# A change to a kernel

A Trainium2 kernel in raw Bass. Each change is traced through the code before it is run; then its result is given, and at the end why.

## The inputs

From the reference program:

~~~python
D_MODEL = 1024
BATCH = 1
SEQ = 2048
DEPTH = 1
CHUNK = 64
Q_BLOCK = 128
A_HEADS = 4
A_DH = D_MODEL // 16
B_HEADS = 8
B_DH = D_MODEL // 16
IDX_HEADS = 16
IDX_DH = 64
TOPK_MAX = 256
D_FF = 4 * D_MODEL
EPS = 1e-6
D_MIX = A_HEADS * 2 * A_DH + B_HEADS * B_DH
IN_SIZES = (A_HEADS * 2 * A_DH, A_HEADS * 2 * A_DH, A_HEADS * 2 * A_DH,
            B_HEADS * B_DH, B_DH, B_DH,
            IDX_HEADS * IDX_DH, IDX_DH, IDX_HEADS)
N_IN = sum(IN_SIZES)
kernel_name = "hybrid_diffattn_dsa_adaln_block"
_drawn_inputs = setup_inputs
def setup_inputs(seed: int = 0) -> dict:
    key = jax.random.key(seed)
    ks = jax.random.split(key, 16)
    nrm = jax.random.normal
    f32 = jnp.float32
    return {
        "x": nrm(ks[0], (BATCH, SEQ, D_MODEL), f32),
        "c": nrm(ks[1], (BATCH, D_MODEL), f32),
        "norm1_g": 1.0 + 0.02 * nrm(ks[2], (DEPTH, D_MODEL), f32),
        "norm2_g": 1.0 + 0.02 * nrm(ks[3], (DEPTH, D_MODEL), f32),
        "w_ada": nrm(ks[4], (DEPTH, D_MODEL, 6 * D_MODEL), f32) * D_MODEL ** -0.5,
        "b_ada": 0.02 * nrm(ks[5], (DEPTH, 6 * D_MODEL), f32),
        "w_in": nrm(ks[6], (DEPTH, D_MODEL, N_IN), f32) * D_MODEL ** -0.5,
        "lam_q1": 0.1 * nrm(ks[7], (DEPTH, A_DH), f32),
        "lam_k1": 0.1 * nrm(ks[8], (DEPTH, A_DH), f32),
        "lam_q2": 0.1 * nrm(ks[9], (DEPTH, A_DH), f32),
        "lam_k2": 0.1 * nrm(ks[10], (DEPTH, A_DH), f32),
        "subln_g": 1.0 + 0.02 * nrm(ks[11], (DEPTH, 2 * A_DH), f32),
        "w_out": nrm(ks[12], (DEPTH, D_MIX, D_MODEL), f32) * D_MIX ** -0.5,
        "w_ff1": nrm(ks[13], (DEPTH, D_MODEL, D_FF), f32) * D_MODEL ** -0.5,
        "w_ff2": nrm(ks[14], (DEPTH, D_FF, D_MODEL), f32) * D_FF ** -0.5,
        "final_g": 1.0 + 0.02 * nrm(ks[15], (D_MODEL,), f32),
    }
def setup_inputs(seed=0):
    import zlib
    import numpy as np
    out = dict(_drawn_inputs(seed))
    spreads = {}
    factors = {'norm2_g': 10.555,
     'lam_q1': 37.576,
     'lam_k1': 59.432,
     'lam_q2': 33.307,
     'lam_k2': 53.107,
     'subln_g': 7.725,
     'final_g': 7.947}
    for name, (base, spread) in spreads.items():
        noise = np.random.default_rng([zlib.crc32(name.encode()), seed]).standard_normal(out[name].shape)
        drawn = base * np.exp(spread * noise) if base else spread * noise
        out[name] = __import__('jax').numpy.asarray(drawn.astype(out[name].dtype))
    for name, factor in factors.items():
        out[name] = (out[name] * factor).astype(out[name].dtype)
    return out
~~~

## The kernel

This version passes the check below. Parts that the changes do not touch are left out, as marked.

~~~python
import math
from contextlib import ExitStack
import concourse.bass as bass
from concourse import mybir
F32 = mybir.dt.float32
F32R = mybir.dt.float32r
I32 = mybir.dt.int32
U8 = mybir.dt.uint8
I8 = mybir.dt.int8
ALU = mybir.AluOpType
ACT = mybir.ActivationFunctionType
AX = mybir.AxisListType
P = 128
SEQ = 2048
DM = 1024
KT = DM // P
FF = 4 * DM
NB = SEQ // P
GT = 512
NG = SEQ // GT
DH = 64
A_HEADS, B_HEADS, I_HEADS = 4, 8, 16
N_IN = 3280
CT = (N_IN + P - 1) // P
LAST_COLS = N_IN - (CT - 1) * P
R_AQ, R_AK, R_AV, R_BQ, R_BK, R_BV, R_IQ, R_IK, R_IW = 0, 512, 1024, 1536, 2048, 2112, 2176, 3200, 3264
TOPK = min(256, SEQ // 4)
EPS = 1e-6
LAM_INIT = 0.8 - 0.6 * math.exp(0.0)
BIG = 1e30
SLOPE_A = [2.0 ** (-8.0 * (h + 1) / A_HEADS) for h in range(A_HEADS)]
SLOPE_B = [2.0 ** (-8.0 * (h + 1) / B_HEADS) for h in range(B_HEADS)]
# ... lines 33 to 35 left out
SCH = 1024
QU = 3
TR = 3
PT = 3
LATENCY, SLACK = 0.1, 0.3
EARLY, LEAD = 0.3, -1.5
INDEX_TILES = list(range(R_IQ // P, CT))
SPLIT = 12
def bc(ap, n=P):
    return ap.partition_broadcast(n)
class Scratch:
    def __init__(self, nc):
# ... lines 48 to 51 left out
        self.gates = t("gates", [2, DM])
        self.mix = t("mix", [SEQ, DM])
        self.av = t("av", [A_HEADS * 2 * DH, SEQ])
        self.masks = nc.dram_tensor("dram_masks", [NB, P, SEQ], U8, kind="Internal").ap()
        self.ranks = t("ranks", [NB - SPLIT, P, SEQ])
        self.x1 = t("x1", [SEQ, DM])
        self.h2 = t("h2", [SEQ, DM])
        self.aop = t("aop", [7, FF // 2, SEQ // 2])
        self.w2_sums = t("w2_sums", [2, FF // 2, DM // 2])
class Keep:
    def __init__(self, nc, ctx):
        def sb(name, shape, dt=F32):
            return ctx.enter_context(nc.sbuf_tensor(name, shape, dt))
# ... lines 65 to 195 stand in the diff
    order += [(i, g) for i in range(EARLY, NI) for g in range(NG)]
    through = [1 + max(n for n, (i, _) in enumerate(order) if i == tile) for tile in range(NI)]
    with ExitStack() as ctx:
        def sb(name, shape, dt=F32):
# ... lines 200 to 206 stand in the diff
        u = sb("u", [P, 2, GT])
        w_raw = sb("w_raw", [P, KT, P])
        w_hi = sb("w_hi", [P, WS, KT, P], F32R)
        w_lo = sb("w_lo", [P, WS, KT, P], F32R)
        ev_hi = sb("ev_hi", [P, EV, GT], F32R)
# ... lines 212 to 218 stand in the diff
        s_std = sem("s_std")
        s_rstd = sem("s_rstd")
        s_xn = sem("s_x_normed")
        s_tp = sem("s_x_transposed")
# ... lines 223 to 225 left out
        s_w = sem("s_w_in")
        s_whi = sem("s_w_hi")
        s_wlo = sem("s_w_lo")
        s_mm = sem("s_products")
        s_ehi = sem("s_evac_hi")
# ... lines 231 to 259 stand in the diff
                    act.wait_ge(s_w, 16 * (i + 1))
                    if i >= WS:
                        act.wait_ge(s_mm, through[i - WS])
                    nc.scalar.activation(w_hi[:, i % WS], w_raw[:], ACT.Copy).then_inc(s_whi, 1)
                def evac(n):
                    act.wait_ge(s_mm, n + 1)
                    if n >= EV:
# ... lines 267 to 282 stand in the diff
                    nc.scalar.activation(rstd[:, cols], rstd[:, cols], ACT.Sqrt).then_inc(s_std, 1)
                def first_parts(g):
                    for k in range(KT):
                        if g and k == KT // 2:
# ... lines 287 to 292 stand in the diff
                first_parts(0)
                for g in range(1, NG):
                    norms(g)
                    evac(2 * g - 2)
                    first_parts(g)
                split_w(EARLY)
                for n in range(EARLY * NG - 2, len(order)):
                    evac(n)
                    i, g = order[n]
                    if i >= EARLY and g == 0 and i + 1 < NI:
                        split_w(i + 1)
            @block.vector
            def _(dve):
                def split_w(i):
                    dve.wait_ge(s_whi, i + 1)
                    nc.vector.tensor_tensor(w_lo[:, i % WS], w_raw[:], w_hi[:, i % WS].bitcast(F32),
                                            ALU.subtract).then_inc(s_wlo, 1)
# ... lines 310 to 320 stand in the diff
                    nc.vector.tensor_scalar(rstd[:, cols], ss[:, cols], 1.0 / DM, EPS, ALU.mult, ALU.add).then_inc(s_var, 1)
                    dve.wait_ge(s_std, g + 1)
# ... lines 323 to 329 stand in the diff
                        n = g * KT + k
                        if g and k == KT // 2:
                            evac(2 * g - 1)
                        if k < KT:
# ... lines 334 to 337 left out
                            nc.vector.tensor_scalar(u[:, k % 2, :], tps[:, k % 4, :], keep.cols[:, 0, k:k + 1],
                                                    keep.cols[:, 1, k:k + 1], ALU.mult, ALU.add).then_inc(s_u, 1)
                        if k:
# ... lines 341 to 349 stand in the diff
                    evac(2 * g - 2)
                    activations(g)
                split_w(EARLY)
                dve.wait_ge(s_sc, 2)
                for n in range(EARLY * NG - 2, len(order)):
                    evac(n)
# ... lines 356 to 370 stand in the diff
                def turn(g, part):
                    pe.wait_ge(s_xn, TG * (g + 1))
                    for k in range(part * KT // 2, (part + 1) * KT // 2):
                        n = g * KT + k
                        if n >= 4:
# ... lines 376 to 387 stand in the diff
                        if g + 1 < NG:
                            turn(g + 1, i)
                    else:
                        pe.wait_ge(s_wlo, i + 1)
                        unit(n, i, g)
REST_TILES = list(range(INDEX_TILES[0]))
FULL_TILES = range(R_AV // P, R_AV // P + 4)
IQU = 2
class Step:
    def __init__(self, kind, engine, cost, key, after=(), **fields):
        self.kind, self.engine, self.cost, self.key = kind, engine, cost, key
        self.after, self.end, self.of = list(after), None, None
        self.block, self.k, self.head, self.c = (fields.get(x) for x in ("block", "k", "head", "c"))
        self.width, self.unit, self.r, self.on_act = (fields.get(x) for x in ("width", "unit", "r", "on_act"))
        self.n, self.tile, self.g, self.part = (fields.get(x) for x in ("n", "tile", "g", "part"))
        self.chunks, self.last, self.marks, self.n_lo = fields.get("chunks"), fields.get("last"), None, None
def indexing_streams():
# ... lines 405 to 409 left out
    for k, b in enumerate(range(2, NB)):
# ... lines 411 to 429 left out
        last = put(chain, Step("start", "DVE", 2.2 + 1.1 * size, k + 1, [add], block=b, k=k, n=n))
        for r in range(TOPK_ROUNDS):
            on_act = r % 8 != 7
            where = k + 1 + 0.5 * r / TOPK_ROUNDS
            last = put(chain, Step("count", "ACT" if on_act else "DVE", (0.5 if on_act else 0.2) + (0.86 if on_act else 1.08) * size,
                                   where, [last], block=b, k=k, r=r, on_act=on_act))
            last = put(chain, Step("judge", "DVE", 0.4, where, [last], block=b, k=k, r=r, on_act=on_act,
                                   last=(r + 1) % 8 == 7))
# ... lines 438 to 440 left out
    for i, tile in enumerate(REST_TILES):
        before = [units[4 * (i - 1) - 1]] if i >= 2 else []
        split = put("split", Step("split", "ACT", 1.05, 100 + i - 1.5, before, tile=tile, n=i))
        lo = put("lo", Step("lo", "DVE", 1.25, 100 + i - 1.5, [split], tile=tile, n=i))
        for g in range(NG):
# ... lines 446 to 448 left out
            for k in range(KT):
                mm = put("mm", Step("mm", "PE", 0.68, where + k / 40, [lo] + ([units[m - 4].of] if m >= 4 else []),
# ... lines 451 to 460 left out
def indexing_plan():
    streams = indexing_streams()
    plan, at = [], {name: 0 for name in streams}
# ... lines 464 to 467 left out
        after = list(job.after)
# ... lines 469 to 494 left out
        _, name, job, begin = best
# ... lines 496 to 508 left out
def indexing(nc, keep, scr, w_in, ht_hi, ht_lo):
    w_view = w_in[0].rearrange("(k p) e -> p k e", p=P)
# ... lines 511 to 518 left out
    with ExitStack() as ctx:
        def sb(name, shape, dt=F32):
            return ctx.enter_context(nc.sbuf_tensor(name, shape, dt))
        def sem(name):
            return ctx.enter_context(nc.semaphore(name))
# ... lines 524 to 535 left out
        ev_hi = sb("r_ev_hi", [P, 2, GT], F32R)
        ev_lo = sb("r_ev_lo", [P, 2, GT], F32R)
        scale = sb("r_scale", [P, len(REST_TILES)])
        steps = sb("steps", [P, 2, TOPK_ROUNDS])
        tk = sb("tk", [P, 2, 8])
        sps = ctx.enter_context(nc.psum_tensor("isps", [P, 2, SCH], F32))
        ps = ctx.enter_context(nc.psum_tensor("r_ps", [P, 4, GT], F32))
        s_k = sem("s_ki_in")
        s_iwt = sem("s_iw_in")
        s_id = sem("s_ident_r")
# ... lines 546 to 550 left out
        s_acc = sem("s_index_summed")
# ... lines 552 to 556 left out
        s_v = sem("s_dve_chain2")
        s_w = sem("s_rest_w_in")
        s_whi = sem("s_rest_w_hi")
        s_wlo = sem("s_rest_w_lo")
        s_mm = sem("s_rest_products")
        s_ehi = sem("s_rest_evac_hi")
        s_elo = sem("s_rest_evac_lo")
        s_st = [sem(f"s_rest_stored{n}") for n in range(2)]
        s_sc = sem("s_rest_scales")
        TK_NT, TK_N, TK_G, TK_R, TK_LO, TK_HI, TK_NEED, TK_T = range(8)
        with nc.Block() as block:
            @block.sync
            def _(sp):
                def load_unit(n):
                    b, head, _ = units[n]
                    if n >= IQU:
                        sp.wait_ge(s_qk, units[n - IQU][2])
                    row = R_IQ + head * DH
                    for dst, src in ((q_hi, scr.proj_hi), (q_lo, scr.proj_lo)):
                        view = src[row:row + 2 * DH, b * P:(b + 1) * P].rearrange("(m p) q -> p m q", p=DH)
                        for r in range(2):
                            sp.dma_start(dst[r * DH:(r + 1) * DH, n % IQU].bitcast(F32), view).then_inc(s_q[n % IQU], 16)
                load_unit(0)
                for r, src in enumerate((scr.proj_hi, scr.proj_lo)):
                    sp.dma_start(ki[r * DH:(r + 1) * DH].bitcast(F32), src[R_IK:R_IK + DH, :]).then_inc(s_k, 16)
                for dst, src in ((w_hi, scr.proj_hi), (w_lo, scr.proj_lo)):
                    sp.dma_start(dst[0:I_HEADS].rearrange("h s k c -> h (s k c)").bitcast(F32),
                                 src[R_IW:R_IW + I_HEADS, :]).then_inc(s_iwt, 16)
                for n in range(1, len(units)):
                    load_unit(n)
            @block.gpsimd
            def _(pool):
                def load_w(i):
                    tile = REST_TILES[i]
                    if i:
                        pool.wait_ge(s_wlo, i)
                    pool.dma_start(w_raw[:], w_view[:, :, tile * P:(tile + 1) * P]).then_inc(s_w, 16)
# ... lines 594 to 713 left out
                def then(ins):
                    step[0] += 1
                    ins.then_inc(s_v, 1)
                    dve.wait_ge(s_v, step[0])
# ... lines 718 to 812 left out
    TG = GT // P
    with ExitStack() as ctx:
        def sb(name, shape, dt=F32):
            return ctx.enter_context(nc.sbuf_tensor(name, shape, dt))
        def sem(name):
            return ctx.enter_context(nc.semaphore(name))
# ... lines 819 to 821 left out
        ps = ctx.enter_context(nc.psum_tensor("v_psum", [P, 4, GT], F32))
        ps2 = ctx.enter_context(nc.psum_tensor("w_psum", [P, 4, GT], F32))
        s_in = [sem(f"s_v_in{n}") for n in range(2)]
        s_id = sem("s_ident_r")
        s_mm = sem("s_v_mm")
# ... lines 827 to 830 left out
            def _(sp):
                for g in range(NG):
                    if g >= 2:
                        sp.wait_ge(s_mm, (g - 1) * TG)
                    tok = slice(g * GT, (g + 1) * GT)
                    sp.dma_start(av[:, g % 2], scr.av[:, tok].rearrange("(c p) t -> p c t", p=P)).then_inc(s_in[g % 2], 16)
                    for part, src in enumerate((scr.proj_hi, scr.proj_lo)):
                        sp.dma_start(bv[:, g % 2, part].bitcast(F32), src[R_BV:R_BV + DH, tok]).then_inc(s_in[g % 2], 16)
            @block.scalar
            def _(act):
                nc.scalar.activation(ident_r[:], keep.ident[0:DH, 0:DH], ACT.Copy).then_inc(s_id, 1)
                for n in range(NB):
                    act.wait_ge(s_mm, n + 1)
                    nc.scalar.activation(va[:, n, :], ps[:, n % 4, :], ACT.Copy).then_inc(s_va, 1)
            @block.vector
            def _(dve):
                for n in range(NB):
                    dve.wait_ge(s_mm, n + 1)
                    nc.vector.tensor_copy(vb[:, n, :], ps2[:, n % 4, 0:DH]).then_inc(s_vb, 1)
            @block.tensor
            def _(pe):
                pe.wait_ge(s_id, 1)
                for n in range(NB):
                    g, t = n // TG, n % TG
                    if t == 0:
                        pe.wait_ge(s_in[g % 2], 48 * (g // 2 + 1))
                    if n >= 4:
                        pe.wait_ge(s_va, n - 3)
                        pe.wait_ge(s_vb, n - 3)
                    tok = slice(t * P, (t + 1) * P)
                    for c in range(4):
                        nc.tensor.transpose(ps[:, n % 4, c * P:(c + 1) * P], av[:, g % 2, c, tok], keep.ident[:])
                    for part in range(2):
                        mm = nc.tensor.matmul(ps2[:, n % 4, 0:DH], bv[:, g % 2, part, tok], ident_r[:],
                                              start=part == 0, stop=part == 1)
                    mm.then_inc(s_mm, 1)
# ... lines 867 to 870 left out
        def sb(name, shape, dt=F32):
            return ctx.enter_context(nc.sbuf_tensor(name, shape, dt))
        def sem(name):
            return ctx.enter_context(nc.semaphore(name))
        def there(tile, least=0):
            return not isinstance(tile, int) or least <= tile < NB
        def steps(eng, step, weights=None):
# ... lines 878 to 890 left out
        gcol = sb("gcol", [P, 2])
# ... lines 892 to 896 left out
        junk = sb("junk2", [P, DM])
# ... lines 898 to 904 left out
        s_c = sem("s_const_in")
        s_gc = sem("s_head_gains")
        s_g1 = sem("s_gate_in")
        s_w = [sem(f"s_wo_in{n}") for n in range(2)]
        s_wh = sem("s_wo_hi")
        s_wl = sem("s_wo_lo")
        s_in = [sem(f"s_mix_in{n}") for n in range(2)]
# ... lines 912 to 971 left out
            def _(act):
                def weights():
                    for k in range(KT):
                        act.wait_ge(s_w[k // 4], 64)
                        nc.scalar.activation(wo_hi[:, k, :], wo_raw[:, k, :], ACT.Copy).then_inc(s_wh, 1)
                act.wait_ge(s_gc, 1)
                def step(t, slot):
                    other = 1 - slot
                    if there(t + 1):
                        act.wait_ge(s_mt, t + 2)
                        if there(t - 1):
                            act.wait_ge(s_o, t)
                        nc.scalar.activation(mt_hi[:, other, 0:4], mps[:, 0:512].rearrange("p (k t) -> p k t", k=4),
                                             ACT.Copy, scale=gcol[:, 1:2])
                        nc.scalar.activation(mt_hi[:, other, 4:KT], mps[:, 512:DM].rearrange("p (k t) -> p k t", k=4),
                                             ACT.Copy).then_inc(s_mh, 1)
                    if there(t - 1):
                        act.wait_ge(s_x1, t)
                        nc.scalar.activation(junk[:], x1[:, other], ACT.Square, accum_out=ss[:, 0:1]).then_inc(s_ss, 1)
                        act.wait_ge(s_var, t)
                        nc.scalar.activation(ss[:, 2:3], ss[:, 1:2], ACT.Sqrt).then_inc(s_std, 1)
                    if there(t + 2):
                        act.wait_ge(s_hs, t + 3)
                        for h in range(4):
                            q = nc.scalar.activation(junk[:, h * P:(h + 1) * P], mix[:, slot, h * P:(h + 1) * P],
                                                     ACT.Square, scale=st[:, 1, h:h + 1], accum_out=st[:, 4, h:h + 1])
                        q.then_inc(s_sq, 1)
                        act.wait_ge(s_q, t + 3)
                        nc.scalar.activation(st[:, 6:8, :], st[:, 4:6, :], ACT.Sqrt).then_inc(s_r, 1)
                steps(act, step, weights)
# ... lines 1002 to 1015 left out
                    def then(ins):
                        n[0] += 1
                        ins.then_inc(s_vm, 1)
                        dve.wait_ge(s_vm, (t + 2) * HEAD_OPS + n[0])
# ... lines 1020 to 1123 left out
    KH = KT // 2
# ... lines 1125 to 1132 left out
        def sb(name, shape, dt=F32):
            return ctx.enter_context(nc.sbuf_tensor(name, shape, dt))
        def sem(name):
            return ctx.enter_context(nc.semaphore(name))
# ... lines 1137 to 1162 left out
        ps = ctx.enter_context(nc.psum_tensor("m_ps", [P, 8, GT], F32))
# ... lines 1164 to 1607 left out
                def then(ins):
                    step[0] += 1
                    ins.then_inc(c_ts, 1)
                    dve.wait_ge(c_ts, step[0])
# ... lines 1612 to 1784 left out
    def __init__(self, kind, engine, cost, key, group=None, after=(), score=None, **fields):
        self.kind, self.engine, self.cost, self.key, self.group = kind, engine, cost, key, group
        self.after, self.score, self.end = list(after), score, None
        self.n = self.relu = self.turn = self.read = self.marks = self.n_unit = None
        self.what, self.block, self.head = fields.get("what"), fields.get("block"), fields.get("head")
        self.m, self.c, self.chunks = fields.get("m"), fields.get("c"), fields.get("chunks")
        self.width, self.last, self.unit = fields.get("width"), fields.get("last"), fields.get("unit")
# ... lines 1792 to 1797 left out
        self.block, self.g, self.n, self.sparse, self.heads, self.tiles = block, g, n, g >= 2, [], block + 1
# ... lines 1799 to 1815 left out
    kept, last = {}, None
    for i in range(SPLIT, NB):
        length, size, where = P * (i + 1), P * (i + 1) / SCH, 6 * i - 18.0
        last = add("fetch", Job("fetch", "Q", 5.0, where, None, [last] if last else [], block=i, length=length))
        last = add("search", Job("start", "DVE", 2.2 + 1.1 * size, where, None, [last], block=i, length=length))
# ... lines 1821 to 1827 left out
        last = add("search", Job("mask", "DVE", 1.2 + 6.6 * size, where, None,
                                 [last] + ([kept[i - 1]] if i > SPLIT else []), block=i, length=length))
# ... lines 1830 to 1913 left out
    at = {name: 0 for name in streams}
# ... lines 1915 to 1919 left out
        after = list(job.after)
# ... lines 1921 to 1958 left out
        _, name, job, begin = best
# ... lines 1960 to 2006 left out
def attention(nc, keep, scr, va, vb, spent):
# ... lines 2008 to 2018 left out
    with ExitStack() as ctx:
        def sb(name, shape, dt=F32):
            return ctx.enter_context(nc.sbuf_tensor(name, shape, dt))
        def sem(name):
            return ctx.enter_context(nc.semaphore(name))
# ... lines 2024 to 2034 left out
        bias = sb("bias", [P, 2, SEQ])
# ... lines 2036 to 2052 left out
        s_exp = sem("s_exps")
# ... lines 2054 to 2063 left out
        s_v = sem("s_dve_chain2")
        s_io = sem("s_iota")
        s_id = sem("s_stacked")
# ... lines 2067 to 2071 left out
        TK_NT, TK_N, TK_G, TK_R, TK_LO, TK_HI, TK_NEED, TK_T = range(8)
        with nc.Block() as block:
# ... lines 2074 to 2272 left out
            def _(dve):
# ... lines 2274 to 2278 left out
                def then(ins):
                    dve.wait_ge(s_v, mark(ins))
# ... lines 2281 to 2288 left out
                for job in plan:
# ... lines 2290 to 2309 left out
                    elif job.kind == "count" and not job.on_act:
                        dve.wait_ge(s_thr, job.marks)
                        nc.vector.tensor_scalar(tie[:, 0:job.length], rank[:, 0:job.length], col(TK_T), None,
                                                ALU.is_ge, ALU.add, accum_out=col(TK_N)).then_inc(s_cnt, 1)
                    elif job.kind == "judge":
# ... lines 2315 to 2321 left out
                        if job.last:
                            then(ins)
                            ins = nc.vector.tensor_scalar(col(TK_T), col(TK_NT), -1.0, None, ALU.mult)
                        ins.then_inc(s_thr, 1)
                    elif job.kind == "mask":
# ... lines 2327 to 2336 left out
                        then(nc.vector.tensor_scalar(under, row, col(TK_HI), None, ALU.is_le, ALU.add,
                                                     accum_out=col(TK_N)))
# ... lines 2339 to 2345 left out
                        nc.vector.tensor_tensor(under, under, tied, ALU.subtract).then_inc(s_mask, 1)
# ... lines 2347 to 2355 left out
                    elif job.kind == "read":
# ... lines 2357 to 2372 left out
                        nc.vector.tensor_tensor_reduce(out=row[:, job.c * SCH:job.c * SCH + job.width],
                                                       in0=sps[:, job.score.n % 2, 0:job.width], in1=add, scale=1.0,
                                                       scalar=-3e38, op0=ALU.add, op1=ALU.max,
                                                       accum_out=st[:, job.c:job.c + 1]).then_inc(s_sf, 1)
# ... lines 2377 to 2383 left out
                    elif job.kind == "combine":
                        dve.wait_ge(s_exp, job.hm + 2)
                        a, b, r = job.hm % 8, (job.hm + 1) % 8, job.head % 8
                        then(nc.vector.reciprocal(fac[:, 0:1], stat[:, b, 3:4]))
                        then(nc.vector.tensor_scalar(fac[:, 1:2], stat[:, a, 3:4], fac[:, 0:1], keep.neg_lam[:],
                                                     ALU.mult, ALU.mult))
                        nc.vector.reciprocal(rinv[:, r:r + 1], stat[:, a, 3:4]).then_inc(s_rinv, 1)
# ... lines 2391 to 2395 left out
                    elif job.kind == "sums":
                        dve.wait_ge(s_exp, job.hm + 2)
                        a, r = job.hm % 8, job.head % 8
                        nc.vector.reciprocal(rinv[:, r:r + 2], stat[:, a:a + 2, 3]).then_inc(s_rinv, 1)
def hybrid_block(nc, x, c, norm1_g, norm2_g, w_ada, b_ada, w_in, lam_q1, lam_k1, lam_q2, lam_k2,
                 subln_g, w_out, w_ff1, w_ff2, final_g, out):
    scr = Scratch(nc)
# ... lines 2403 to 2413 stand in the diff
            va = inner.enter_context(nc.sbuf_tensor("va", [P, NB, 512], F32))
            vb = inner.enter_context(nc.sbuf_tensor("vb", [P, NB, DH], F32))
            values(nc, keep, scr, va, vb)
            attention(nc, keep, scr, va, vb, spent)
        output(nc, keep, scr, x, subln_g, w_out)
        mlp(nc, keep, scr, w_ff1, w_ff2, final_g, out)
_INS = ["x", "c", "norm1_g", "norm2_g", "w_ada", "b_ada", "w_in", "lam_q1", "lam_k1", "lam_q2", "lam_k2",
# ... lines 2421 to 2435 left out
~~~

## The check

Each version is built for the chip and then run in the instruction-level simulator with its race detector on. The run must end, and the outputs must be finite and agree with the reference within bounds. A version can fail by a data race, a semaphore race, a deadlock, NaN or inf, wrong values, a read of memory that it has not written, or a refusal by the build. The simulator fills memory that was never written with NaN and refuses most reads of bytes that still belong to an earlier tile.

## Change 1, to the kernel above

~~~diff
--- before.py
+++ after.py
@@ -65,131 +65,21 @@
         self.ident = sb("ident", [P, P])
         self.cols = sb("cols", [P, 4, KT])
         self.neg_lam = sb("neg_lam", [P, 1])
-def modulation(nc, keep, scr, c, norm1_g, norm2_g, w_ada, b_ada, lam_q1, lam_k1, lam_q2, lam_k2):
+def index_projection(nc, keep, scr, x, w_in, ht_hi, ht_lo, xt_first, c, norm1_g, norm2_g, w_ada, b_ada,
+                     lam_q1, lam_k1, lam_q2, lam_k2):
     EC = 6 * DM // GT
-    w_view = w_ada[0].rearrange("(p k) e -> p k e", k=KT)
-    with ExitStack() as ctx:
-        def sb(name, shape, dt=F32):
-            return ctx.enter_context(nc.sbuf_tensor(name, shape, dt))
-        def sem(name):
-            return ctx.enter_context(nc.semaphore(name))
-        WB = 3
-        w = sb("ada_w", [P, WB, KT, GT])
-        bias = sb("ada_bias", [P, 6 * DM])
-        mod = sb("ada_mod", [P, 6, DM])
-        gn = sb("ada_gn", [P, 2, DM])
-        rows = sb("ada_rows", [P, 2, DM])
-        ccol = sb("ccol", [P, KT])
-        ecol = sb("ecol", [P, KT])
-        cond = sb("cond", [P, KT])
-        ones = sb("ones", [P, P])
-        condb = sb("condb", [P, KT, P])
-        lamt = sb("lamt", [P, 4, DH])
-        lamj = sb("lamj", [P, DH])
-        lams = sb("lams", [P, 4])
-        acc = ctx.enter_context(nc.psum_tensor("ada_psum", [P, 4, GT], F32))
-        cps = ctx.enter_context(nc.psum_tensor("col_psum", [P, GT], F32))
-        s_in = sem("s_small_in")
-        s_gain = sem("s_bias_in")
-        s_w = [sem(f"s_ada_w{n}") for n in range(WB)]
-        s_exp = sem("s_c_exp")
-        s_cond = sem("s_cond")
-        s_mm = sem("s_ada_mm")
-        s_mod = sem("s_ada_mod")
-        s_rows = sem("s_ada_rows")
-        s_cps = sem("s_cols_mm")
-        s_lam = sem("s_lam")
-        s_v = sem("s_dve_step")
-        s_id = sem("s_ident")
-        s_gate = sem("s_gate_out")
-        s_keep = sem("s_keep")
-        with nc.Block() as block:
-            @block.sync
-            def _(sp):
-                sp.dma_start(ccol[:], c.rearrange("o (p k) -> p (o k)", k=KT)).then_inc(s_in, 16)
-                for n, x in enumerate((lam_q1, lam_k1, lam_q2, lam_k2)):
-                    sp.dma_start(lamt[:, n, :], bc(x[0])).then_inc(s_in, 16)
-                for e in range(EC):
-                    if e >= WB:
-                        sp.wait_ge(s_mm, e - WB + 1)
-                    sp.dma_start(w[:, e % WB], w_view[:, :, e * GT:(e + 1) * GT]).then_inc(s_w[e % WB], 16)
-                    if e == 1:
-                        sp.dma_start(bias[:], bc(b_ada[0])).then_inc(s_gain, 16)
-                        sp.dma_start(gn[:, 0, :], bc(norm1_g[0])).then_inc(s_gain, 16)
-                        sp.dma_start(gn[:, 1, :], bc(norm2_g[0])).then_inc(s_gain, 16)
-                sp.wait_ge(s_mod, EC)
-                sp.dma_start(scr.gates[0:1, :], mod[0:1, 2, :]).then_inc(s_gate, 16)
-                sp.dma_start(scr.gates[1:2, :], mod[0:1, 5, :]).then_inc(s_gate, 16)
-                sp.wait_ge(s_gate, 32)
-            @block.gpsimd
-            def _(pool):
-                nc.gpsimd.memset(keep.ident[:], 0.0).then_inc(s_id, 1)
-                pool.wait_ge(s_id, 1)
-                nc.gpsimd.affine_select(out=keep.ident[:], in_=keep.ident[:], compare_op=ALU.not_equal,
-                                        fill=1.0, base=0, pattern=[[-1, P]], channel_multiplier=1).then_inc(s_id, 1)
-            @block.scalar
-            def _(act):
-                act.wait_ge(s_in, 16 * 5)
-                nc.scalar.activation(ecol[:], ccol[:], ACT.Exp, scale=-1.0).then_inc(s_exp, 1)
-                act.wait_ge(s_lam, 2)
-                nc.scalar.activation(lams[:, 2:4], lams[:, 0:2], ACT.Exp).then_inc(s_exp, 1)
-            @block.vector
-            def _(dve):
-                step = [0]
-                def then(ins):
-                    step[0] += 1
-                    ins.then_inc(s_v, 1)
-                    dve.wait_ge(s_v, step[0])
-                nc.vector.memset(ones[:], 1.0)
-                dve.wait_ge(s_exp, 1)
-                then(nc.vector.tensor_scalar(ecol[:], ecol[:], 1.0, None, ALU.add))
-                then(nc.vector.reciprocal(ecol[:], ecol[:]))
-                then(nc.vector.tensor_tensor(cond[:], ccol[:], ecol[:], ALU.mult))
-                for k in range(KT):
-                    last = nc.vector.tensor_scalar(condb[:, k, :], ones[:], cond[:, k:k + 1], None, ALU.mult)
-                last.then_inc(s_cond, 1)
-                for n in range(2):
-                    nc.vector.tensor_tensor_reduce(out=lamj[:], in0=lamt[:, 2 * n, :], in1=lamt[:, 2 * n + 1, :],
-                                                   scale=1.0, scalar=0.0, op0=ALU.mult, op1=ALU.add,
-                                                   accum_out=lams[:, n:n + 1]).then_inc(s_lam, 1)
-                    dve.wait_ge(s_lam, n + 1)
-                dve.wait_ge(s_exp, 2)
-                nc.vector.scalar_tensor_tensor(out=keep.neg_lam[:], in0=lams[:, 3:4], scalar=-LAM_INIT,
-                                               in1=lams[:, 2:3], op0=ALU.add, op1=ALU.subtract).then_inc(s_keep, 1)
-                dve.wait_ge(s_gain, 16 * 3)
-                for e in range(EC):
-                    dve.wait_ge(s_mm, e + 1)
-                    nc.vector.tensor_tensor(mod[:, e // 2, (e % 2) * GT:(e % 2 + 1) * GT], acc[:, e % 4, :],
-                                            bias[:, e * GT:(e + 1) * GT], ALU.add).then_inc(s_mod, 1)
-                dve.wait_ge(s_mod, EC)
-                for n, m in enumerate((1, 4)):
-                    nc.vector.scalar_tensor_tensor(out=rows[:, n, :], in0=mod[:, m, :], scalar=1.0, in1=gn[:, n, :],
-                                                   op0=ALU.add, op1=ALU.mult).then_inc(s_rows, 1)
-                dve.wait_ge(s_cps, 1)
-                nc.vector.tensor_copy(keep.cols[:], cps[:, 0:4 * KT].rearrange("p (a k) -> p a k", a=4)).then_inc(s_keep, 1)
-            @block.tensor
-            def _(pe):
-                pe.wait_ge(s_cond, 1)
-                for e in range(EC):
-                    pe.wait_ge(s_w[e % WB], 16 * (e // WB + 1))
-                    if e >= 4:
-                        pe.wait_ge(s_mod, e - 3)
-                    for k in range(KT):
-                        mm = nc.tensor.matmul(acc[:, e % 4, :], condb[:, k, :], w[:, e % WB, k, :],
-                                              start=(k == 0), stop=(k == KT - 1))
-                    mm.then_inc(s_mm, 1)
-                pe.wait_ge(s_rows, 2)
-                for a, row in enumerate((rows[0:1, 0, :], mod[0:1, 0, :], rows[0:1, 1, :], mod[0:1, 3, :])):
-                    for k in range(KT):
-                        mm = nc.tensor.matmul(cps[:, a * KT + k:a * KT + k + 1], row[:, k * P:(k + 1) * P],
-                                              ones[0:1, 0:1], start=True, stop=True)
-                mm.then_inc(s_cps, 1)
-def index_projection(nc, keep, scr, x, w_in, ht_hi, ht_lo):
+    FIRST_CHUNKS = (2, 3, 0, 1)
+    CHUNKS = FIRST_CHUNKS + tuple(range(4, EC))
+    KH = KT // 2
+    B_SH1, B_SC1, B_G1, B_SH2, B_SC2, B_G2 = range(0, 6 * KT, KT)
+    VEC, TURNED = 64, 256
+    ada_view = w_ada[0].rearrange("(p k) e -> p k e", k=KT)
     w_view = w_in[0].rearrange("(k p) e -> p k e", p=P)
     x_view = x[0].rearrange("(g t p) d -> g p t d", p=P, t=GT // P)
     TG = GT // P
     EV = 2
-    WS = 3
+    WS = 2
+    PB = 3
     EARLY = 2
     NI = len(INDEX_TILES)
     order = [(i, g) for g in range(NG) for i in range(EARLY)]
@@ -200,7 +90,21 @@
             return ctx.enter_context(nc.sbuf_tensor(name, shape, dt))
         def sem(name):
             return ctx.enter_context(nc.semaphore(name))
-        xt = sb("xt", [P, 2, TG, DM])
+        xt_second = sb("xt", [P, TG, DM])
+        ada = sb("ada_w", [P, 2, KH, GT])
+        acc = sb("ada_sums", [P, 2, GT])
+        vec = sb("ada_vectors", [P, P])
+        vcol = sb("ada_vector_cols", [P, P])
+        mcol = sb("ada_cols", [P, KT])
+        gcol = sb("gate_cols", [P, P])
+        grow = sb("gate_rows", [2 * KT, P])
+        ccol = sb("ccol", [P, KT])
+        ecol = sb("ecol", [P, KT])
+        cond = sb("cond", [P, KT])
+        ones = sb("ones", [P, 2])
+        lamt = sb("lamt", [P, 4, DH])
+        lamj = sb("lamj", [P, DH])
+        lams = sb("lams", [P, 4])
         junk = sb("junk", [P, DM], mybir.dt.bfloat16)
         ss = sb("ss", [P, NB])
         rstd = sb("rstd", [P, NB])
@@ -212,7 +116,8 @@
         ev_lo = sb("ev_lo", [P, EV, GT], F32R)
         scale = sb("scale", [P, 1])
         tps = ctx.enter_context(nc.psum_tensor("tps", [P, 4, GT], F32))
-        ps = ctx.enter_context(nc.psum_tensor("ps", [P, 4, GT], F32))
+        ps = ctx.enter_context(nc.psum_tensor("ps", [P, PB, GT], F32))
+        cps = ctx.enter_context(nc.psum_tensor("col_psum", [P, GT], F32))
         s_x = [sem(f"s_x_in_{n}") for n in range(2)]
         s_ss = sem("s_sum_squares")
         s_var = sem("s_variance")
@@ -231,29 +136,92 @@
         s_elo = sem("s_evac_lo")
         s_st = [sem(f"s_stored{n}") for n in range(EV)]
         s_sc = sem("s_scales")
+        s_c = sem("s_c_in")
+        s_lin = sem("s_lam_in")
+        s_vec = sem("s_vectors_in")
+        s_exp = sem("s_c_exp")
+        s_lam = sem("s_lam")
+        s_id = sem("s_ident")
+        s_ones = sem("s_ones")
+        s_ada = [sem(f"s_ada_in{n}") for n in range(2)]
+        s_acc = sem("s_ada_summed")
+        s_col = sem("s_ada_cols")
+        s_vt = sem("s_vectors_turned")
+        s_v = sem("s_dve_step")
+        s_cols = sem("s_norm1_cols")
+        s_gc = sem("s_gate_cols")
+        s_gt = sem("s_gates_turned")
+        s_gr = sem("s_gate_rows")
+        s_gate = sem("s_gate_out")
+        def xt(g):
+            return xt_second if g % 2 else xt_first
+        def ada_after(n):
+            i = (n - EARLY * NG) // 3
+            return len(FIRST_CHUNKS) + i if n >= EARLY * NG and (n - EARLY * NG) % 3 == 0 and i < EC - 4 else None
         with nc.Block() as block:
             @block.gpsimd
             def _(pool):
-                for i, tile in enumerate(INDEX_TILES):
+                def load_w(i):
+                    tile = INDEX_TILES[i]
                     cols = LAST_COLS if tile == CT - 1 else P
                     if i:
                         pool.wait_ge(s_wlo, i)
                     pool.dma_start(w_raw[:, :, 0:cols], w_view[:, :, tile * P:tile * P + cols]).then_inc(s_w, 16)
+                def load_ada(at):
+                    for h in range(2):
+                        pool.wait_ge(s_acc, KT * (at - 1) + KH * (h + 1))
+                        e = CHUNKS[at]
+                        pool.dma_start(ada[:, h], ada_view[:, h * KH:(h + 1) * KH, e * GT:(e + 1) * GT]).then_inc(s_ada[h], 16)
+                nc.gpsimd.memset(keep.ident[:], 0.0).then_inc(s_id, 1)
+                pool.wait_ge(s_id, 1)
+                nc.gpsimd.affine_select(out=keep.ident[:], in_=keep.ident[:], compare_op=ALU.not_equal,
+                                        fill=1.0, base=0, pattern=[[-1, P]], channel_multiplier=1).then_inc(s_id, 1)
+                pool.dma_start(vec[0:6 * KT, :], b_ada[0].rearrange("(a b) -> a b", b=P)).then_inc(s_vec, 16)
+                pool.dma_start(vec[6 * KT:7 * KT, :], norm1_g[0].rearrange("(a b) -> a b", b=P)).then_inc(s_vec, 16)
+                pool.dma_start(vec[7 * KT:8 * KT, :], norm2_g[0].rearrange("(a b) -> a b", b=P)).then_inc(s_vec, 16)
+                load_w(0)
+                for n, v in enumerate((lam_q1, lam_k1, lam_q2, lam_k2)):
+                    pool.dma_start(lamt[:, n, :], bc(v[0])).then_inc(s_lin, 16)
+                load_w(1)
+                load_w(2)
+                load_ada(4)
+                load_w(3)
+                load_w(4)
+                load_ada(5)
+                load_ada(6)
+                load_w(5)
+                load_ada(7)
+                load_w(6)
+                load_ada(8)
+                load_w(7)
+                load_ada(9)
+                load_ada(10)
+                load_w(8)
+                load_ada(11)
             @block.sync
             def _(sp):
-                for g in range(2):
-                    sp.dma_start(xt[:, g], x_view[g]).then_inc(s_x[g], 16)
+                sp.dma_start(ccol[:], c.rearrange("o (p k) -> p (o k)", k=KT)).then_inc(s_c, 16)
+                sp.dma_start(xt(0)[:], x_view[0]).then_inc(s_x[0], 16)
+                for at, e in enumerate(FIRST_CHUNKS):
+                    for h in range(2):
+                        if at:
+                            sp.wait_ge(s_acc, KT * (at - 1) + KH * (h + 1))
+                        sp.dma_start(ada[:, h], ada_view[:, h * KH:(h + 1) * KH, e * GT:(e + 1) * GT]).then_inc(s_ada[h], 16)
+                sp.dma_start(xt(1)[:], x_view[1]).then_inc(s_x[1], 16)
                 for n, (i, g) in enumerate(order):
                     if n % EARLY == 0 and n // EARLY + 2 < NG:
                         sp.wait_ge(s_tp, KT * (n // EARLY + 1))
-                        sp.dma_start(xt[:, n // EARLY % 2], x_view[n // EARLY + 2]).then_inc(s_x[n // EARLY % 2], 16)
+                        sp.dma_start(xt(n // EARLY)[:], x_view[n // EARLY + 2]).then_inc(s_x[n // EARLY % 2], 16)
                     sp.wait_ge(s_elo, n + 1)
                     row = INDEX_TILES[i] * P
                     for part, dst in ((ev_hi, scr.proj_hi), (ev_lo, scr.proj_lo)):
                         sp.dma_start(dst[row:row + P, g * GT:(g + 1) * GT],
                                      part[:, n % EV, :].bitcast(F32)).then_inc(s_st[n % EV], 16)
+                sp.wait_ge(s_gr, 1)
+                sp.dma_start(scr.gates.rearrange("n (k p) -> (n k) p", p=P), grow[:]).then_inc(s_gate, 16)
                 for slot in range(EV):
                     sp.wait_ge(s_st[slot], 32 * (len(order) // EV))
+                sp.wait_ge(s_gate, 16)
             @block.scalar
             def _(act):
                 def split_w(i):
@@ -267,16 +235,16 @@
                         act.wait_ge(s_st[n % EV], 32 * (n // EV))
                     if order[n][0] == NI - 1:
                         act.wait_ge(s_sc, 2)
-                        e = nc.scalar.activation(ev_hi[:, n % EV, :], ps[:, n % 4, :], ACT.Copy, scale=scale[:])
+                        e = nc.scalar.activation(ev_hi[:, n % EV, :], ps[:, n % PB, :], ACT.Copy, scale=scale[:])
                     else:
-                        e = nc.scalar.activation(ev_hi[:, n % EV, :], ps[:, n % 4, :], ACT.Copy)
+                        e = nc.scalar.activation(ev_hi[:, n % EV, :], ps[:, n % PB, :], ACT.Copy)
                     e.then_inc(s_ehi, 1)
                 def norms(g):
                     act.wait_ge(s_x[g % 2], 16 * (g // 2 + 1))
                     for t in range(TG):
                         if g or t:
                             act.wait_ge(s_ss, g * TG + t)
-                        nc.scalar.activation(junk[:], xt[:, g % 2, t, :], ACT.Square,
+                        nc.scalar.activation(junk[:], xt(g)[:, t, :], ACT.Square,
                                              accum_out=ss[:, g * TG + t:g * TG + t + 1]).then_inc(s_ss, 1)
                     act.wait_ge(s_var, g + 1)
                     cols = slice(g * TG, (g + 1) * TG)
@@ -287,6 +255,10 @@
                             evac(2 * g - 1)
                         act.wait_ge(s_u, g * KT + k + 1)
                         nc.scalar.activation(ht_hi[:, g, k, :], u[:, k % 2, :], ACT.Copy).then_inc(s_hh, 1)
+                act.wait_ge(s_c, 16)
+                nc.scalar.activation(ecol[:], ccol[:], ACT.Exp, scale=-1.0).then_inc(s_exp, 1)
+                act.wait_ge(s_lam, 2)
+                nc.scalar.activation(lams[:, 2:4], lams[:, 0:2], ACT.Exp).then_inc(s_exp, 1)
                 norms(0)
                 for i in range(EARLY):
                     split_w(i)
@@ -310,11 +282,54 @@
                 def evac(n):
                     dve.wait_ge(s_ehi, n + 1)
                     by = scale[:] if order[n][0] == NI - 1 else 1.0
-                    nc.vector.scalar_tensor_tensor(out=ev_lo[:, n % EV, :], in0=ps[:, n % 4, :], scalar=by,
+                    nc.vector.scalar_tensor_tensor(out=ev_lo[:, n % EV, :], in0=ps[:, n % PB, :], scalar=by,
                                                    in1=ev_hi[:, n % EV, :].bitcast(F32),
                                                    op0=ALU.mult, op1=ALU.subtract).then_inc(s_elo, 1)
+                    if ada_after(n) is not None:
+                        for h in range(2):
+                            ada_sums(ada_after(n), h)
+                step = [0]
+                def then(ins):
+                    step[0] += 1
+                    ins.then_inc(s_v, 1)
+                    dve.wait_ge(s_v, step[0])
+                def ada_sums(at, h):
+                    dve.wait_ge(s_ada[h], 16 * (at + 1))
+                    if h == 0 and at >= 2:
+                        dve.wait_ge(s_col, at - 1)
+                    for k in range(h * KH, (h + 1) * KH):
+                        if k == 0:
+                            ins = nc.vector.tensor_scalar(acc[:, at % 2, :], ada[:, h, k % KH, :], cond[:, k:k + 1], None,
+                                                          ALU.mult)
+                        else:
+                            dve.wait_ge(s_acc, KT * at + k)
+                            ins = nc.vector.scalar_tensor_tensor(out=acc[:, at % 2, :], in0=ada[:, h, k % KH, :],
+                                                                 scalar=cond[:, k:k + 1], in1=acc[:, at % 2, :],
+                                                                 op0=ALU.mult, op1=ALU.add)
+                        ins.then_inc(s_acc, 1)
+                def sums_of(block, dst):
+                    return nc.vector.tensor_tensor(dst, cps[:, block:block + KT], vcol[:, block:block + KT], ALU.add)
+                def norm_cols(n, scale_block, shift_block, done):
+                    dve.wait_ge(s_col, done)
+                    then(sums_of(scale_block, mcol[:]))
+                    nc.vector.scalar_tensor_tensor(out=keep.cols[:, 2 * n, :], in0=mcol[:], scalar=1.0,
+                                                   in1=vcol[:, (6 + n) * KT:(7 + n) * KT], op0=ALU.add, op1=ALU.mult)
+                    return sums_of(shift_block, keep.cols[:, 2 * n + 1, :])
+                nc.vector.memset(ones[:], 1.0).then_inc(s_ones, 1)
+                nc.vector.memset(vec[DH:P, :], 0.0).then_inc(s_ones, 1)
+                nc.vector.memset(gcol[:], 0.0).then_inc(s_ones, 1)
                 nc.vector.memset(scale[0:DH], 1.0).then_inc(s_sc, 1)
                 nc.vector.memset(scale[DH:P], IW_SCALE).then_inc(s_sc, 1)
+                dve.wait_ge(s_exp, 1)
+                then(nc.vector.tensor_scalar(ecol[:], ecol[:], 1.0, None, ALU.add))
+                then(nc.vector.reciprocal(ecol[:], ecol[:]))
+                then(nc.vector.tensor_tensor(cond[:], ccol[:], ecol[:], ALU.mult))
+                dve.wait_ge(s_lin, 64)
+                for n in range(2):
+                    nc.vector.tensor_tensor_reduce(out=lamj[:], in0=lamt[:, 2 * n, :], in1=lamt[:, 2 * n + 1, :],
+                                                   scale=1.0, scalar=0.0, op0=ALU.mult, op1=ALU.add,
+                                                   accum_out=lams[:, n:n + 1]).then_inc(s_lam, 1)
+                    dve.wait_ge(s_lam, n + 1)
                 def norms(g):
                     cols = slice(g * TG, (g + 1) * TG)
                     dve.wait_ge(s_ss, (g + 1) * TG)
@@ -323,7 +338,7 @@
                     nc.vector.reciprocal(rstd[:, cols], rstd[:, cols]).then_inc(s_rstd, 1)
                     dve.wait_ge(s_rstd, g + 1)
                     for t in range(TG):
-                        nc.vector.tensor_scalar(xt[:, g % 2, t, :], xt[:, g % 2, t, :],
+                        nc.vector.tensor_scalar(xt(g)[:, t, :], xt(g)[:, t, :],
                                                 rstd[:, g * TG + t:g * TG + t + 1], None, ALU.mult).then_inc(s_xn, 1)
                 def activations(g):
                     for k in range(KT + 1):
@@ -341,9 +356,22 @@
                             dve.wait_ge(s_hh, n)
                             nc.vector.tensor_tensor(ht_lo[:, g, k - 1, :], u[:, (k - 1) % 2, :],
                                                     ht_hi[:, g, k - 1, :].bitcast(F32), ALU.subtract).then_inc(s_hl, 1)
+                for h in range(2):
+                    ada_sums(0, h)
+                dve.wait_ge(s_exp, 2)
+                nc.vector.scalar_tensor_tensor(out=keep.neg_lam[:], in0=lams[:, 3:4], scalar=-LAM_INIT,
+                                               in1=lams[:, 2:3], op0=ALU.add, op1=ALU.subtract)
+                dve.wait_ge(s_vt, 1)
+                nc.vector.tensor_copy(vcol[:], cps[:, VEC:VEC + P])
+                ada_sums(1, 0)
                 norms(0)
+                ada_sums(1, 1)
                 for i in range(EARLY):
                     split_w(i)
+                for at in range(2, 4):
+                    for h in range(2):
+                        ada_sums(at, h)
+                then(norm_cols(0, B_SC1, B_SH1, 4))
                 activations(0)
                 for g in range(1, NG):
                     norms(g)
@@ -356,15 +384,21 @@
                     i, g = order[n]
                     if i >= EARLY and g == 0 and i + 1 < NI:
                         split_w(i + 1)
+                    if n == len(order) - 3:
+                        norm_cols(1, B_SC2, B_SH2, EC)
+                        sums_of(B_G1, gcol[:, 0:KT])
+                        sums_of(B_G2, gcol[:, KT:2 * KT]).then_inc(s_gc, 1)
+                        dve.wait_ge(s_gt, 1)
+                        nc.vector.tensor_copy(grow[:], cps[0:2 * KT, TURNED:TURNED + P]).then_inc(s_gr, 1)
             @block.tensor
             def _(pe):
                 def unit(n, i, g):
-                    if n >= 4:
-                        pe.wait_ge(s_elo, n - 3)
+                    if n >= PB:
+                        pe.wait_ge(s_elo, n - PB + 1)
                     m = 0
                     for k in range(KT):
                         for a, b in ((w_hi, ht_hi), (w_hi, ht_lo), (w_lo, ht_hi)):
-                            mm = nc.tensor.matmul(ps[:, n % 4, :], a[:, i % WS, k, :], b[:, g, k, :],
+                            mm = nc.tensor.matmul(ps[:, n % PB, :], a[:, i % WS, k, :], b[:, g, k, :],
                                                   start=(m == 0), stop=(m == 3 * KT - 1))
                             m += 1
                     mm.then_inc(s_mm, 1)
@@ -376,12 +410,32 @@
                             pe.wait_ge(s_u, n - 3)
                         for t in range(TG):
                             tr = nc.tensor.transpose(tps[:, k % 4, t * P:(t + 1) * P],
-                                                     xt[:, g % 2, t, k * P:(k + 1) * P], keep.ident[:])
+                                                     xt(g)[:, t, k * P:(k + 1) * P], keep.ident[:])
                         tr.then_inc(s_tp, 1)
+                def columns(at):
+                    pe.wait_ge(s_acc, KT * (at + 1))
+                    for j in range(GT // P):
+                        col = CHUNKS[at] * (GT // P) + j
+                        mm = nc.tensor.matmul(cps[:, col:col + 1], acc[:, at % 2, j * P:(j + 1) * P], ones[:, 0:1],
+                                              start=True, stop=True)
+                    mm.then_inc(s_col, 1)
+                pe.wait_ge(s_id, 2)
+                pe.wait_ge(s_vec, 48)
+                pe.wait_ge(s_ones, 3)
+                nc.tensor.matmul(cps[:, VEC:VEC + P], vec[:], keep.ident[:], start=True, stop=True).then_inc(s_vt, 1)
+                columns(0)
                 turn(0, 0)
+                for at in range(1, 4):
+                    columns(at)
                 turn(0, 1)
                 pe.wait_ge(s_wlo, EARLY)
                 for n, (i, g) in enumerate(order):
+                    if ada_after(n - 2) is not None:
+                        columns(ada_after(n - 2))
+                    if n == len(order) - 1:
+                        pe.wait_ge(s_gc, 1)
+                        nc.tensor.matmul(cps[:, TURNED:TURNED + P], gcol[:], keep.ident[:], start=True,
+                                         stop=True).then_inc(s_gt, 1)
                     if i < EARLY:
                         pe.wait_ge(s_hl, KT * (g + 1))
                         unit(n, i, g)
@@ -2403,11 +2457,14 @@
     with ExitStack() as ctx:
         keep = Keep(nc, ctx)
         first = nc.free_semaphores[0]
-        modulation(nc, keep, scr, c, norm1_g, norm2_g, w_ada, b_ada, lam_q1, lam_k1, lam_q2, lam_k2)
+        with ExitStack() as over:
+            over.enter_context(nc.sbuf_tensor("before_last_group", [P, (NG - 1) * KT, GT], F32))
+            xt_first = over.enter_context(nc.sbuf_tensor("xt_first", [P, GT // P, DM], F32))
         with ExitStack() as inner:
             ht_hi = inner.enter_context(nc.sbuf_tensor("ht_hi", [P, NG, KT, GT], F32R))
             ht_lo = inner.enter_context(nc.sbuf_tensor("ht_lo", [P, NG, KT, GT], F32R))
-            index_projection(nc, keep, scr, x, w_in, ht_hi, ht_lo)
+            index_projection(nc, keep, scr, x, w_in, ht_hi, ht_lo, xt_first, c, norm1_g, norm2_g, w_ada, b_ada,
+                             lam_q1, lam_k1, lam_q2, lam_k2)
             indexing(nc, keep, scr, w_in, ht_hi, ht_lo)
         spent = range(first, nc.free_semaphores[0])
         with ExitStack() as inner:
~~~

### Trace

1. The hunks in order.
- `modulation` is removed with its block, buffers and semaphores; `index_projection` takes its inputs. `WS` goes from 3 to 2, `PB = 3` is new.
- `xt` splits into `xt_first` and `xt_second`. New SBUF: `ada`, `acc`, `vec`, `vcol`, `mcol`, `gcol`, `grow`, `ccol`, `ecol`, `cond`, `ones`, `lamt`, `lamj`, `lams`.
- `ps` shrinks to 3 banks; `cps` is one new bank. 4 + 3 + 1 = 8 banks.
- New semaphores `s_c` to `s_gate`. Pool writes `ident` and loads `vec`, `lamt`, `w_raw` and `ada` chunks 4 to 11. SP loads `ccol`, x and four `ada` chunks, and stores `grow`.
- ACT uses `n % PB` and `xt(g)`, and runs the two Exps.
- DVE gains `ada_sums`, `sums_of`, `norm_cols`, memsets, the `cond` chain and the `vcol` copy.
- PE gains `columns`, the `vec` turn and the `gcol` turn, all into `cps`.
- The caller allocates `xt_first` in a scope that closes before `ht_hi` and `ht_lo` are allocated.

2. Numbers. `CT` = 26, `INDEX_TILES` = 17..25, `NI` = 9, `len(order)` = 8 + 28 = 36, `EC` = 12. `ada_after(n)` gives 4..11 at n = 8, 11, ..., 29. `through[0]` = 7, `through[1]` = 8, `through[2]` = 12.

3. Is the bank `cps` shared by PE and DVE without order? The Trainium skill, page "PSUM — Partial Sum Buffer", states that two engines on one bank and quadrant at once collide even on disjoint columns, and that guards go by bank. `cps` is [128, 512] fp32, one 2 KiB bank on all quadrants.
- PE issues the `vec` matmul into `cps[:, 64:192]` with `then_inc(s_vt, 1)`. Then `columns(0)` waits `s_acc >= 8` and writes columns 8..11 (`CHUNKS[0]` = 2).
- DVE runs `ada_sums(0, h)`, which brings `s_acc` to 8, then the `neg_lam` instruction, `dve.wait_ge(s_vt, 1)` and `tensor_copy(vcol[:], cps[:, VEC:VEC + P])`.
- The copy waits on `s_vt` only. The first DVE wait on `s_col` is in `ada_sums(2, 0)`, well after the copy.
- `columns(0)` waits on `s_acc >= 8` only, and that increment comes from the instruction two places ahead of the copy.
- Both are released by `s_acc` reaching 8, and no semaphore joins them. PE writes columns 8..11 while DVE reads columns 64..191 of the same bank. This is an unordered pair on every schedule, in the first chunk.

4. The later reads of `cps`. `norm_cols(0, ...)` waits `s_col >= 4`, the last write so far. The next write, `columns(4)` at n = 10, waits `s_acc >= 40`, which DVE gives after `then(norm_cols(0, ...))` has completed; that wait closes it. `norm_cols(1, ...)` waits `s_col >= 12`, the `gcol` turn waits `s_gc`, and the `grow` copy waits `s_gt`. Each `start=True` clears bits and leaves data, so earlier columns remain readable.

5. Same-engine neighbours on DVE. The Trainium skill, page "VectorE: DVE Perf Modes", warns that a read after a write on the same engine needs a semaphore or an intervening instruction.
- The `vcol` copy has no increment. Its first reader, `sums_of`, comes after waits on `s_acc` for many later DVE instructions.
- `ada_sums` chains by `dve.wait_ge(s_acc, KT * at + k)`; k = 0 reads `cond` after `then`.
- `keep.cols[:, 0]` is followed by `then(...)` on the next instruction before `activations(0)` reads it.
- `memset(gcol)` precedes the `sums_of` writes by the whole phase. No stale read appears here.

6. The `ada` ring. Chunk `at`, half h, loads after `s_acc >= 8(at-1) + 4(h+1)`. For at = 1 the values are 4 and 8, for at = 4 they are 28 and 32, for at = 11 they are 84 and 88. Each is the end of the readers of that half. `s_ada[h]` has one DMA in flight, so `16 * (at + 1)` is exact. The `acc` slot `at % 2` is rewritten after `s_col >= at - 1`, which is `columns(at - 2)`.

7. Deadlock at the start? DVE: `ada_sums(1, 0)`, `norms(0)`, `ada_sums(1, 1)`, two splits, chunks 2 and 3. PE: `columns(0)`, `turn(0, 0)` (n < 4, only `s_xn`), `columns(1..3)`, then `turn(0, 1)` on `s_u`. `ada_sums(2, 0)` needs `s_col >= 1` and `ada_sums(3, 0)` needs 2, both given before `turn(0, 1)`. `load_w(1)` needs `s_wlo >= 1`, which does not depend on the `lamt` loads queued ahead of it. SP's `xt(1)` load follows `s_acc >= 24`. No cycle forms.

8. Deadlock from `WS = 2`? ACT's `split_w(2)` waits `s_mm >= 7`. Unit 6 needs `s_hl >= 32` and `s_elo >= 4`, both given inside `activations(3)`; unit 7 needs `s_elo >= 5`, evac(4), which precedes it. `split_w(3)` follows evac(8) and waits 8. `split_w(4)` follows evac(12) and waits 12.
- Pool against DVE: chunk 4 at n = 8 precedes `load_w(3)` in the Pool order and needs `s_acc >= 32`. `load_w(4)` needs `s_wlo >= 4`, given at n = 8. Chunk 5 is used at n = 11, chunk 6 at 14, `load_w(5)` follows split 4 at n = 12 and is used at 16. Chunk 11 follows `load_w(8)` (`s_wlo >= 8` at n = 24) and is used at 29. Each load is reachable before its use.
- PE's `columns(ada_after(n - 2))` needs evac(n − 2), already possible. At n = 35 `s_gc` comes at DVE's n = 33, and DVE's `s_gt` wait precedes evac(34), which unit 35 does not need (`s_elo >= 33`).

9. The alias. `before_last_group` is 24 × 2 KiB = 48 KiB, so if freed space is reused `xt_first` (16 KiB) lies over `ht_hi[:, 3]`. `xt_first` holds groups 0 and 2. `ht_hi[:, 3, 0]` is written after `s_u >= 25`, whose `u` comes from `turn(3, 0)`, and PE issues that after both turns of group 2. The matmuls complete in order, so the overwrite follows the last read. The DMA writes the bytes under the name `xt_first` before each read. Whether the builder accepts a tensor whose scope has closed is not printed.

10. Space and values. SBUF per partition: ht 128 KiB, `xt` 16, `ada` 16, `acc` 4, `junk` 2, `u` 4, `w_raw` 4, `w_hi` and `w_lo` 16, `ev` 8, smalls about 4: about 202 KiB, under 208, and below the earlier 212 − 16 pattern only by the dropped slot; the earlier total was 128 + 32 + 2 + 4 + 4 + 24 + 8 = 202, so it is unchanged. `vec` rows 0..63 are loaded and 64..127 zeroed. `vcol` column a holds row a, matching the blocks of 8 in `cps`; the norm gains sit at 48..63. `grow` row `n*8 + k` matches the `gates` view.

11. Weighing. Semaphore counts, order and values hold. The one fault found is step 3: the `vcol` copy and `columns(0)` touch the single `cps` bank with no wait between them, early in the first phase and on every schedule. The alias of step 9 is ordered and rests otherwise on unseen builder behaviour, so it ranks below. The forecast is a data race by PSUM bank conflict.

Verdict before the run: it fails with a data race (chance of passing: 17 in 100).

### Result

The version failed with a data race.

~~~text
PsumBankConflict: PSUM bank conflict (core 0): PE WRITE(col_psum) and the earlier DVE READ(col_psum) both use PSUM bank 7, partitions 0-31, and nothing orders them: the earlier instruction is DVE instruction #22 and engine PE is only synchronized with DVE instructions through #20.
Prior Instruction I-536 : DVE TensorCopy wait:S[s_vectors_turned]>=1 out=[dt.float32@ada_vector_cols_set:[[128, 128], [1, 128]]] in=[dt.float32@col_psum_set+64:[[512, 128], [1, 128]]] 
Current Instruction I-1071 :  PE Matmult wait:S[s_ada_summed]>=8 out=[dt.float32@col_psum_set+8:[[512, 128], [1, 1]]] in=[dt.float32@ones_set:[[2, 128], [1, 1]], dt.float32@ada_sums_set:[[1024, 128], [1, 128]]] start_tensor_calc=True stop_tensor_calc=True tile_size=(128, 128) tile_position=(0, 0) 
  Fil
~~~

## Trying a fix

Step 3 of the trace already found this: DVE instruction #22 is its `vcol` copy, and I-1071, writing `col_psum` from column 8, is `columns(0)`. Its wait for `s_ada_summed` at 8 covers DVE only through #20. `columns(0)` has to wait until that copy completes.

~~~diff
--- before.py
+++ after.py
@@ -363,5 +363,5 @@
                                                in1=lams[:, 2:3], op0=ALU.add, op1=ALU.subtract)
                 dve.wait_ge(s_vt, 1)
-                nc.vector.tensor_copy(vcol[:], cps[:, VEC:VEC + P])
+                nc.vector.tensor_copy(vcol[:], cps[:, VEC:VEC + P]).then_inc(s_ones, 1)
                 ada_sums(1, 0)
                 norms(0)
@@ -424,4 +424,5 @@
                 pe.wait_ge(s_ones, 3)
                 nc.tensor.matmul(cps[:, VEC:VEC + P], vec[:], keep.ident[:], start=True, stop=True).then_inc(s_vt, 1)
+                pe.wait_ge(s_ones, 4)
                 columns(0)
                 turn(0, 0)
~~~

The copy brings `s_ones` to 4, and PE waits for 4 before its next write of `cps`, so the pair is ordered. That increment follows PE's wait for 3 through `s_vt`, so the older wait stays sound. The copy needs nothing from `columns(0)`, hence no cycle. Later uses of `cps` already have waits. The remaining risk is a hidden fault, chiefly the reused bytes of `xt_first` or left-out code. Chance of passing: 86 in 100.

The patched version stopped with an error in the simulator.

~~~text
RuntimeError: Attempt to update semaphore #127 s_ada_in0 in software dma but it must start at 0 and instead its value is 64
~~~

### A second try, on top of the first

The bank conflict is gone; the first cause held, and a second fault it hid now shows. The message names `s_ada_in0`, which is `s_ada[0]`, at 64 when a software DMA first updates it. SP's four `FIRST_CHUNKS` loads of half 0 give 4 * 16 = 64; then `load_ada(4)` on Pool increments the same semaphore. The simulator demands 0 at the first software use. The change set this off by splitting the chunks between two queues; `s_ada[1]` has the same slip. The Pool loads need their own pair, one per half, and DVE must count chunks 4 to 11 from it, 16 * (at - 3). Moving all loads to one queue would alter more. The new pair takes the place of `s_cols`, which nothing uses. No other semaphore printed in this block counts DMAs from both queues.

~~~diff
--- before.py
+++ after.py
@@ -149,5 +149,5 @@
         s_vt = sem("s_vectors_turned")
         s_v = sem("s_dve_step")
-        s_cols = sem("s_norm1_cols")
+        s_late = [sem(f"s_ada_late{n}") for n in range(2)]
         s_gc = sem("s_gate_cols")
         s_gt = sem("s_gates_turned")
@@ -172,5 +172,5 @@
                         pool.wait_ge(s_acc, KT * (at - 1) + KH * (h + 1))
                         e = CHUNKS[at]
-                        pool.dma_start(ada[:, h], ada_view[:, h * KH:(h + 1) * KH, e * GT:(e + 1) * GT]).then_inc(s_ada[h], 16)
+                        pool.dma_start(ada[:, h], ada_view[:, h * KH:(h + 1) * KH, e * GT:(e + 1) * GT]).then_inc(s_late[h], 16)
                 nc.gpsimd.memset(keep.ident[:], 0.0).then_inc(s_id, 1)
                 pool.wait_ge(s_id, 1)
@@ -295,5 +295,8 @@
                     dve.wait_ge(s_v, step[0])
                 def ada_sums(at, h):
-                    dve.wait_ge(s_ada[h], 16 * (at + 1))
+                    if at < len(FIRST_CHUNKS):
+                        dve.wait_ge(s_ada[h], 16 * (at + 1))
+                    else:
+                        dve.wait_ge(s_late[h], 16 * (at + 1 - len(FIRST_CHUNKS)))
                     if h == 0 and at >= 2:
                         dve.wait_ge(s_col, at - 1)
~~~

SP's pair ends at 64 and the Pool pair starts at 0, reaching 128 after eight chunks. `load_ada(4)` still waits `s_acc` at 28 and 32, so each half's readers are done and one DMA per semaphore is in flight. The block has one semaphore more than before. What remains is the total of semaphores with left-out phases, and the bytes of `xt_first` under `ht_hi`, which the run may not have reached. Chance of passing: 84 in 100.

The patched version passed the check.

The runs confirm both mends: the first patch removed the bank conflict, and the second let the version pass (not run on a chip). Each cures its fault: PE now waits for the `vcol` read, and `s_ada[h]` and `s_late[h]` each count one queue. The first gives up the overlap of `columns(0)` with the `keep.neg_lam` instruction and the copy. The copy could instead increment `s_vt`, with PE waiting for 2.

## Why change 1 failed

The first rule comes from the Trainium skill, page "PSUM — Partial Sum Buffer": two engines on one bank and quadrant collide even on disjoint columns. Before the change, DVE read `cps` once, after `s_cps`, and PE wrote nothing to it afterwards.

The second rule is one that the second run applied: a semaphore that a software DMA updates must be 0 at its first such update. The Trainium skill, page "DMA: Bandwidth & Descriptors", gives the same rule: dedicate one semaphore, at 0 at the first DMA use. Before the change SP issued every `w_ada` load, so no Pool DMA updated those semaphores. The change moved chunks 4 to 11 to Pool but kept the pair that SP had already raised. The total that DVE waited for was right; the starting value was not.

A chip would be harmed by the first fault when the two accesses overlap. The PSUM page reports error 1004 and wrong data for the colliding reader, here `vcol`, which carries the biases and norm gains (not run on a chip).

The trace in hindsight. Step 3 decided the first run, with its point that the increment comes from the instruction "two places ahead of the copy".

Step 6 missed the second fault. Its count `16 * (at + 1)` is right as a total, but it did not ask which queue raises `s_ada[h]`, although step 1 lists loads of `ada` by both SP and Pool. Step 11's "The one fault found is step 3" therefore left one fault hidden.

Step 3's "Both are released by `s_acc` reaching 8" is true of `columns(0)` only: the copy has no wait for that count and merely follows in DVE's program order. The pair is unordered all the same.

Step 7 is false where it says that `s_wlo >= 1` does not depend on the `lamt` loads: DVE runs `dve.wait_ge(s_lin, 64)` before `split_w(0)`, so it does. Those loads wait for nothing and stand ahead of `load_w(1)` in Pool's order, so there is still no cycle.

Step 8 is false in one place: `s_elo >= 4` for unit 6 comes from evac(3), which is `evac(2 * g - 1)` inside `activations(2)`, not `activations(3)`. It comes earlier than stated, so the conclusion holds. Step 10's sum of about 202 KiB holds, but its phrase "the earlier 212 − 16 pattern" matches no figure in the code.

The pass of the patched version settles step 9's doubt: `xt_first` from a closed scope is accepted by the build and the simulator. That the overlap falls on `ht_hi[:, 3]` rested on allocator behaviour that is not printed.

To carry over. When a phase is merged so that one PSUM bank holds several column ranges used by PE and DVE, check for each PE write that a wait at or before it on PE can be met only after every earlier DVE read of that bank has completed, and check each DVE read against the PE writes in the same way; disjoint columns give no protection. When loads are split between SP and Pool, check also that each semaphore that a Pool DMA updates is still 0 at its first such update; here a pair kept for Pool's loads alone met it.
